# A change to a kernel

A Trainium2 kernel in raw Bass. Each change is traced through the code before it is run; then its result is given, and at the end why.

## The inputs

From the reference program:

~~~python
D_MODEL = 1024
BATCH = 1
SEQ = 256
DEPTH = 1
CTX_LEN = 256
GRID_W = 64
FOURIER_W = 512
FOURIER_GROUPS = 8
RWKV_W = D_MODEL - FOURIER_W
HEAD = 64
N_HEADS = RWKV_W // HEAD
N_DIR = 2
DECAY_RANK = 64
ICLR_RANK = 64
GATE_RANK = 128
D_FF = 2816
RWKV_PROJ_W = 3 * RWKV_W + N_DIR * DECAY_RANK + N_DIR * ICLR_RANK + GATE_RANK
PROJ_W = FOURIER_W + RWKV_PROJ_W
NORM_EPS = 1e-6
GN_EPS = 64e-5
KK_EPS = 1e-12
N_META = 16
Q_BLOCK = 128
EPS = 1e-6
A_HEADS = 8
A_HEAD_DIM = 64
A_QK_WIDTH = A_HEADS * 2 * A_HEAD_DIM
A_V_WIDTH = A_HEADS * 2 * A_HEAD_DIM
B_HEADS = 8
B_KV_HEADS = 2
B_GROUP = B_HEADS // B_KV_HEADS
B_HEAD_DIM = 128
B_Q_WIDTH = B_HEADS * B_HEAD_DIM
B_KV_WIDTH = B_KV_HEADS * B_HEAD_DIM
ROPE_THETA = 10000.0
SPLITS = (A_QK_WIDTH, A_QK_WIDTH, A_V_WIDTH, B_Q_WIDTH, B_KV_WIDTH, B_KV_WIDTH, D_MODEL, D_MODEL)
IN_WIDTH = sum(SPLITS)
N_EXPERTS = 16
EXPERT_FF = 512
CAPACITY_FACTOR = 2
_drawn_inputs = setup_inputs
def setup_inputs(seed=0):
    out = dict(first_inputs(seed))
    for name, value in second_inputs(seed + 1).items():
        if name != "x":
            out[name + "_2"] = value
    return out
def setup_inputs(seed=0):
    import zlib
    import numpy as np
    out = dict(_drawn_inputs(seed))
    spreads = {}
    factors = {'c_ctx': 2.788,
     'decay_w2': 8.0,
     'iclr_a2': 4.795,
     'k_k': 5.703,
     'k_a': 3.854,
     'gn_g': 5.808,
     'gn_b': 6.207,
     'fourier_g': 3.351,
     'ffn_conv_b': 4.426,
     'g_mix_2': 2.984,
     'lambda_q1_2': 8.0,
     'lambda_k1_2': 2.685,
     'g_subln_2': 4.588,
     'g_qnorm_2': 8.0,
     'g_knorm_2': 8.0,
     'g_ffn_2': 3.752}
    for name, (base, spread) in spreads.items():
        noise = np.random.default_rng([zlib.crc32(name.encode()), seed]).standard_normal(out[name].shape)
        drawn = base * np.exp(spread * noise) if base else spread * noise
        out[name] = jnp.asarray(drawn.astype(out[name].dtype))
    for name, factor in factors.items():
        out[name] = (out[name] * factor).astype(out[name].dtype)
    return out
~~~

## The kernel

This version passes the check below. Parts that the changes do not touch are left out, as marked.

~~~python
from contextlib import ExitStack
import math
import numpy as np
import concourse.bass as bass
from concourse import mybir
ALU = mybir.AluOpType
ACT = mybir.ActivationFunctionType
AX = mybir.AxisListType.X
F32 = mybir.dt.float32
P = 128
D = 1024
KD = D // P
TX = 256
TC = 256
TB = TX + TC
FW = 512
RW = 512
HEAD = 64
NJ = RW // P
C = 64
DFF = 2816
NG = DFF // P
GRID = 64
ROWS = TX // GRID
# ... lines 25 to 29 left out
L = META + TX
QC = ((0, 128), (128, 128), (256, 16))
AH = 8
# ... lines 33 to 45 left out
def constant_tables():
# ... lines 47 to 51 left out
    t["sign"] = np.where(i < 64, 1.0, -1.0)[:, None]
# ... lines 53 to 55 left out
    for d in range(2):
        before = (a < b) if d == 0 else (a > b)
        after = (a > b) if d == 0 else (a < b)
# ... lines 59 to 68 stand in the diff
    cc = np.arange(g)
    ang = 2 * np.pi * np.outer(cc, cc) / g
# ... lines 71 to 74 left out
    tt = np.arange(TX)
    ang = 2 * np.pi * (np.outer(tt, tt) % TX) / TX
    scale = 1.0 / math.sqrt(TX * g)
# ... lines 78 to 81 left out
    half, quarter = 64, 32
# ... lines 83 to 96 left out
    dist = np.abs(pos[:, None] - pos[None, :]).astype(float)
    dist[:META, :] = 0
    dist[:, :META] = 0
    for k, (q0, nq) in enumerate(QC):
# ... lines 101 to 105 left out
def placed(names_and_widths):
    at, out = 0, {}
# ... lines 108 to 125 left out
class Places:
    def __init__(self, tensor, start, end):
        self.tensor, self.at, self.end = tensor, start, end
    def take(self, *shape):
        n = int(np.prod(shape))
        v = self.tensor[:, self.at:self.at + n]
        self.at += n
        assert self.at <= self.end, (self.at, self.end)
        if len(shape) == 2:
            return v.rearrange("p (a b) -> p a b", a=shape[0])
        if len(shape) == 3:
            return v.rearrange("p (a b c) -> p a b c", a=shape[0], b=shape[1])
        if len(shape) == 4:
            return v.rearrange("p (a b c d) -> p a b c d", a=shape[0], b=shape[1], c=shape[2])
        return v
class Tally:
    def __init__(self, sem, start=0):
        self.sem, self.n = sem, start
    def __call__(self, instruction):
        instruction.then_inc(self.sem, 1)
        self.n = self.n + 1
    def wait(self, engine):
        engine.wait_ge(self.sem, self.n)
class Unit:
    def __init__(self, diff, head, tile, first_map, out_head):
        self.diff, self.head, self.tile = diff, head, tile
# ... lines 152 to 161 left out
def two_blocks(nc, dram, out):
    with ExitStack() as ctx:
        mem = ctx.enter_context(nc.sbuf_tensor("mem", [P, (nc.sbuf_usable_end - nc.sbuf_base) // 64 * 16 - 16], F32))
        ps = ctx.enter_context(nc.psum_tensor("ps", [P, 8, 512], F32))
        sems = {}
        def S(name):
            if name not in sems:
                sems[name] = ctx.enter_context(nc.semaphore(name))
            return sems[name]
        def bank(b):
            return ps[:, b, :]
        total = mem.shape[1]
# ... lines 174 to 185 left out
        tokens = whole.take(KD, TB)
        xres = tokens[:, :, TC:TB]
        arena = whole.at
        def cst(name):
            a, n = CONST[name]
            return consts[:, a:a + n]
        def prm(name, i=0, n=1):
            return params[:, PARAM[name] + i:PARAM[name] + i + n]
        ident = cst("ident")
# ... lines 195 to 200 left out
        kk = m1.take(NJ, TB)
# ... lines 202 to 214 left out
        assert at_cum.at == arena + 2 * KD * TB + NJ * TX + 3 * NJ * TB + NJ * TX
        spectrum = at_cum.take(2, NJ, 2 * P)
        mod_rows = at_cum.take(2, 512)
        at_y = Places(mem, at_cum.at + 1024 + 512 + 512 + 256, total)
        decay_w = at_y.take(RW)
        iclr_w = at_y.take(RW)
# ... lines 221 to 239 stand in the diff
        rw = mp.take(NJ, TX)
        bonus = mp.take(NJ, TX)
        ysq = mp.take(NJ, TX)
        t4 = mp.take(NJ, TX)
        mf = Places(mem, arena, total)
# ... lines 245 to 253 left out
        lam_s = m2.take(8)
# ... lines 255 to 268 left out
        V = m2.take(3, 10, P)
        oa, ob = va, ka
# ... lines 271 to 279 stand in the diff
            return late[:, a:a + n]
        me = Places(mem, expert_at, total)
        utok = me.take(3, D)
        sel = me.take(3, NE, SLOTS)
        xring = [me.take(WBLK) for _ in range(2)]
# ... lines 285 to 316 left out
        def load_block(sp, b, free=True):
# ... lines 318 to 320 left out
            sp.dma_start(ring[b % RING][:, 0:n], dram["weights"][b, :, 0:n]).then_inc(use[b % RING], 16)
# ... lines 322 to 327 left out
        NORMS = {"norm1": (0, 0), "four": (1, 8), "norm2": (2, 12), "final1": (3, 20), "gmix": (4, 28),
                 "gffn": (5, 36), "last": (6, 44)}
# ... lines 330 to 336 stand in the diff
                "kept_by_scalar": ("keys_kept", "values_kept", "A2_kept", "A2T_kept", "A4_kept", "inverse8_kept",
                               "M_kept", "MT_kept", "M2_kept", "M2T_kept", "M4_kept", "held_kept",
                               "removed_kept"),
                "kept_by_vector": ("gram0_kept", "gram1_kept", "A_kept", "Q0_kept", "Q1_kept", "Q2_kept",
                               "R1_kept", "R2_kept", "R3_kept")}
        def turns_of(name):
            return S([k for k, jobs in JOBS.items() if name in jobs][0])
        def turn(name, s, d):
            jobs = [jobs for jobs in JOBS.values() if name in jobs][0]
            return turns_of(name), s * (2 * len(jobs)) + (2 * jobs.index(name) + d + 1)
# ... lines 347 to 357 left out
        def _(sp):
# ... lines 359 to 383 left out
        def _(pe):
            mm = nc.tensor.matmul
# ... lines 386 to 471 left out
            for j in range(NJ):
# ... lines 473 to 477 left out
                mm(bank(4), cst("headones"), kk_sq[:, j % 2, :], start=True, stop=True).then_inc(S("kk_sums"), 1)
            pe.wait_ge(S("mixed_kept"), 2)
# ... lines 480 to 583 stand in the diff
            with pe.Fori(0, 4) as s:
# ... lines 585 to 632 left out
            for e in range(10):
                if n >= 4:
                    pe.wait_ge(S("V_kept"), n - 3)
                src = va[:, e, :] if e < 8 else vb[:, e - 8, :]
# ... lines 637 to 645 left out
            for e in range(10):
# ... lines 647 to 649 left out
                src = qb[:, e, :] if e < 8 else kb[:, e - 8, :]
                mm(bank(5 + e % 2)[:, 0:L], cst2("rotate"), src, start=True, stop=True).then_inc(S("qk_turned"), 1)
            def scores(n):
                un = units[n]
                q0, nq = QC[un.tile]
# ... lines 655 to 658 left out
                if n >= 2:
                    pe.wait_ge(S("scores_read"), n - 1)
# ... lines 661 to 666 left out
                last.then_inc(S("scores"), 1)
            def turn_weights(n):
                un = units[n]
                q0, nq = QC[un.tile]
                for m in range(un.maps):
                    w = un.first_map + m
                    pe.wait_ge(S("weights"), w + 1)
                    if w >= 2:
                        pe.wait_ge(S("weights_kept"), 2 * (w - 1))
# ... lines 676 to 682 stand in the diff
                un = units[n]
                for m in range(un.maps):
                    hd = un.out_head + m
                    pe.wait_ge(S("weights_kept"), 2 * (un.first_map + m + 1))
                    if hd >= 2:
                        pe.wait_ge(S("attended_kept"), hd - 1)
                    e = un.head if un.diff else 8 + un.head // 4
                    for t, (t0, nt) in enumerate(QC):
# ... lines 691 to 703 stand in the diff
                    pe.wait_ge(S("head_roots"), 10 + e)
                mm(bank(4)[:, 0:L], cst("ones"), sqq[e % 2], start=True, stop=True).then_inc(S("head_sums"), 1)
# ... lines 706 to 796 left out
        def bc(ap, *shape):
            return ap.to_broadcast(list(shape))
# ... lines 799 to 802 left out
        def by_pair(b, width):
            return bank(b)[:, 0:NJ * width].rearrange("p (j c) -> p j c", j=NJ)
        @block.scalar
        def _(act):
# ... lines 807 to 832 left out
            for j in range(19):
# ... lines 834 to 837 left out
                elif j < 16:
                    dst = r[:, j - 4, :] if j < 8 else k[:, j - 8, :] if j < 12 else v[:, j - 12, :]
# ... lines 840 to 864 left out
            for j in range(NJ + 1):
# ... lines 866 to 870 left out
                if j >= 1:
# ... lines 872 to 874 left out
                    A(root, bank(4), ACT.Sqrt, bias=KK_EPS).then_inc(S("kk_root"), 1)
# ... lines 876 to 878 left out
            def steps(s, outputs):
                at = lambda d: 2 * s + d + 1
                for d in range(2):
# ... lines 882 to 884 left out
                    A(EI[d], cum[:, d, :, bass.ds(t, C)], ACT.Exp, scale=LOG_DECAY).then_inc(S("decays"), 1)
                def keep(name, b, dst, *waits, scale=1.0):
                    for d in range(2):
                        act.wait_ge(*turn(name, s, d))
                        for w in waits:
                            act.wait_ge(*turn(w, s, d))
# ... lines 891 to 916 stand in the diff
                        t = s * C - TC if d == 0 else s * -C + (TB - C)
                        A(y[:, d, :, bass.ds(t, C)], by_pair(4 * d + 3, C), ACT.Copy).then_inc(S("y_kept"), 1)
                act.wait_ge(S("state_kept"), 4 * s + 4)
            act.wait_ge(S("sums_before"), 2)
            with act.Fori(0, 4) as s:
                steps(s, False)
            with act.Fori(4, 8) as s:
# ... lines 924 to 927 left out
            A(y[:, 1, :, :], four_chunks(6), ACT.Sqrt, scale=1.0 / HEAD, bias=GN_EPS).then_inc(S("var_root"), 1)
            norm("norm2", xres, sq2, KD, TX, 7, root, EPS, wait=lambda c: act.wait_ge(S("wout_taken"), c + 1))
            for c in range(KD):
                act.wait_ge(S("h2_scaled"), c + 1)
                A(h2[:, c, :], h2[:, c, :], ACT.Identity, bias=mod[:, 24 + c, 0:1]).then_inc(S("h2_ready"), 1)
# ... lines 933 to 935 left out
            for j in range(2 * NG):
# ... lines 937 to 939 left out
                dst = g[:, j, :] if j < NG else acc[:, j % 2, :]
                A(dst, bank(j % 4)[:, 0:TX], ACT.Identity, scale=prm("ffn_conv", 4 * 2 * NG + j),
                  bias=prm("ffn_b", j)).then_inc(S("ffn_mid"), 1)
# ... lines 943 to 947 left out
            for j in range(52):
                act.wait_ge(S("proj2"), j + 1)
                dst = (qa[:, j, :] if j < 8 else ka[:, j - 8, :] if j < 16 else va[:, j - 16, :] if j < 24
# ... lines 951 to 953 left out
            def head_norm(name, head, n, width=P):
                for e in range(n + 1):
                    if e < n:
                        if e >= 2:
                            act.wait_ge(S("head_sums"), HEAD_NORMS[name] + e - 1)
                        A(sqq[e % 2], head(e), ACT.Square).then_inc(S("head_squares"), 1)
                    if e >= 1:
# ... lines 961 to 963 left out
                        A(rt2, bank(4)[:, 0:L], ACT.Sqrt, scale=1.0 / width, bias=EPS).then_inc(S("head_roots"), 1)
# ... lines 965 to 967 left out
            A(lam_s[:, 2:4], lam_s[:, 0:2], ACT.Exp).then_inc(S("lam_exp"), 1)
            def exponentials(n):
# ... lines 970 to 983 stand in the diff
                q0, nq = QC[un.tile]
                for m in range(un.maps):
                    w = un.first_map + m
                    buf = WT[(un.out_head + m) % 2]
                    act.wait_ge(S("weights_turned"), w + 1)
                    if un.tile == 0 and un.out_head + m >= 2:
                        act.wait_ge(S("attended"), un.out_head + m - 1)
                    b = bank(4 + w % 2)
                    A(buf[:, 0:2, q0:q0 + nq], b[:, 0:2 * P].rearrange("p (t q) -> p t q", t=2)[:, :, 0:nq], ACT.Copy)\
                        .then_inc(S("weights_kept"), 1)
                    A(buf[0:16, 2, q0:q0 + nq], b[0:16, 2 * P:2 * P + nq], ACT.Copy).then_inc(S("weights_kept"), 1)
            def keep_attended(n):
                un = units[n]
                for m in range(un.maps):
                    hd = un.out_head + m
# ... lines 999 to 1011 stand in the diff
            act.wait_ge(S("logits_shifted"), 2)
            for rows, t0, t1 in ((P, 0, 2), (16, 2, 3)):
                A(aff[0:rows, t0:t1, :], logit[0:rows, t0:t1, :], ACT.Exp).then_inc(S("logits_exp"), 1)
            for c in range(KD):
# ... lines 1016 to 1018 left out
                A(utok[0:16, 2, c * P:(c + 1) * P], b[0:16, 2 * P:3 * P], ACT.Copy).then_inc(S("utok_kept"), 1)
            for i in range(NE // 2):
                act.wait_ge(S("selT"), i + 1)
                act.wait_ge(S("places_turned"), 1)
                A(selT[:, i, :], bank(5 + i % 2)[:, 0:L], ACT.Copy).then_inc(S("selT_kept"), 1)
            def keep_gathered(i):
                for half in range(2):
                    act.wait_ge(S("gathered"), 2 * i + half + 1)
# ... lines 1027 to 1047 left out
        def _(dve):
            V_ = nc.vector
            tt, stt, ts = V_.tensor_tensor, V_.scalar_tensor_tensor, V_.tensor_scalar
# ... lines 1051 to 1077 left out
            for q in range(12):
                n_seq = 1 if q < 4 else 2
                dst = r[:, q, :] if q < 4 else k[:, q - 4, :] if q < 8 else v[:, q - 8, :]
                dst = dst.rearrange("p (n t) -> p n t", n=n_seq)
                src = bank((q + 4) % 4)[:, 0:n_seq * TX].rearrange("p (n t) -> p n t", n=n_seq)
# ... lines 1083 to 1091 left out
            for j in range(NJ):
# ... lines 1093 to 1095 left out
                V_.reciprocal(rstd, root).then_inc(S("kk_recip"), 1)
                dve.wait_ge(S("kk_recip"), j + 1)
                tt(kk[:, j, :], kk[:, j, :], rstd, ALU.mult).then_inc(S("kk_unit"), 1)
            dve.wait_ge(S("kk_unit"), NJ)
            apply_norm("four", four, four, TX, root, rstd, lambda c: prm("fourier_g", c), "four_norm", NJ)
            for d in range(2):
                dve.wait_ge(S("lora_taken"), 16)
                for j in range(NJ):
                    x, o, keep = cum_before[:, d, j, :], cum[:, d, j, :], cst("keep%d" % d)
                    if d == 1:
                        x, o, keep = x[:, ::-1], o[:, ::-1], keep[:, ::-1]
                    last = V_.tensor_tensor_scan(o, keep, x, 0.0, ALU.mult, ALU.add)
                last.then_inc(S("sums"), 1)
            dve.wait_ge(S("proj"), 19)
# ... lines 1110 to 1148 stand in the diff
                        tt(Q[d], by_pair(4 * d + b, P), Q[d], ALU.add).then_inc(turns_of(name + "_kept"), 1)
# ... lines 1150 to 1156 stand in the diff
            with dve.Fori(0, 4) as s:
                steps(s, False)
            with dve.Fori(4, 8) as s:
                steps(s, True)
            n = Tally(S("mix_steps"))
            dve.wait_ge(S("y_kept"), 8)
            tt(y[:, 0, :, :], y[:, 0, :, :], y[:, 1, :, :], ALU.add).then_inc(S("y_sum"), 1)
            dve.wait_ge(S("mean_sums"), NJ)
            dve.wait_ge(S("y_sum"), 1)
            stt(out=y[:, 0, :, :], in0=four_chunks(2), scalar=-1.0 / HEAD, in1=y[:, 0, :, :], op0=ALU.mult,
                op1=ALU.add).then_inc(S("y_centred"), 1)
# ... lines 1168 to 1188 left out
            for j in range(2 * NG):
                dst = (g[:, j, :] if j < NG else acc[:, j % 2, :]).rearrange("p (r c) -> p r c", r=ROWS)
                src = bank(j % 4)[:, 0:TX].rearrange("p (r c) -> p r c", r=ROWS)
# ... lines 1192 to 1203 left out
            for c in range(KD):
                half, q = c // 4, c % 4
# ... lines 1206 to 1235 left out
            for e in range(10):
# ... lines 1237 to 1240 left out
                tt(sqq[e % 2], bank(5 + e % 2)[:, 0:L], cst2("rope_sin"), ALU.mult).then_inc(S("qk_sined"), 1)
                tt(qk(e), qk(e), cst2("rope_cos"), ALU.mult).then_inc(S("qk_cosined"), 1)
                dve.wait_ge(S("qk_sined"), e + 1)
                dve.wait_ge(S("qk_cosined"), e + 1)
                tt(qk(e), qk(e), sqq[e % 2], ALU.add).then_inc(S("qk_rotated"), 1)
            n = Tally(S("lam_steps"))
            dve.wait_ge(S("lam_exp"), 1)
            n(ts(lam_s[:, 4:5], lam_s[:, 2:3], -1.0, -LAM_INIT, ALU.mult, ALU.add))
            n.wait(dve)
            n(tt(lam_s[:, 5:6], lam_s[:, 3:4], lam_s[:, 4:5], ALU.add))
            n.wait(dve)
# ... lines 1252 to 1298 stand in the diff
                dve.wait_ge(S("branch_a"), j + 1)
                tt(ga[:, j, :], bank(j % 4)[:, 0:L], ga[:, j, :], ALU.mult).then_inc(S("branch_a_taken"), 1)
            n = Tally(S("branch_b_steps"))
# ... lines 1302 to 1307 left out
            for j in range(KD):
                dve.wait_ge(S("wout2"), j + 1)
                tt(H[:, j, :], bank(j % 4)[:, 0:L], H[:, j, :], ALU.add).then_inc(S("wout2_taken"), 1)
# ... lines 1311 to 1338 left out
            src = aff_e
            for _ in range((CAP - 1) // 8):
# ... lines 1341 to 1344 left out
                src = left
# ... lines 1346 to 1378 left out
            def pair(i):
# ... lines 1380 to 1382 left out
                for c in range(KD):
                    dve.wait_ge(S("spread"), i * KD + c + 1)
                    tt(H[:, c, :], bank(6 + c % 2)[:, 0:L], H[:, c, :], ALU.add).then_inc(S("added"), 1)
# ... lines 1386 to 1390 left out
        def _(pool):
# ... lines 1392 to 1397 left out
            pool.wait_ge(S("ka_rest"), 1)
            pool.wait_ge(S("kk_unit"), NJ)
# ... lines 1400 to 1406 stand in the diff
                    n(tt(T0[d], a, per_channel(prm("k_a", 0, NJ), NJ, C), ALU.mult))
                    n(tt(T1[d], a, kk[:, :, bass.ds(t, C)], ALU.mult))
                    n(G.tensor_copy(V0[d], v[:, :, bass.ds(t, C)]))
                    n.wait(pool)
                    n(tt(T0[d], T0[d], per_channel(ka_rest, NJ, C), ALU.add))
                    n.wait(pool)
                    n(tt(T0[d], T0[d], k[:, :, bass.ds(t, C)], ALU.mult))
                    n.wait(pool)
# ... lines 1415 to 1420 stand in the diff
                steps(s, False)
            with pool.Fori(4, 8) as s:
                steps(s, True)
            pool.wait_ge(S("state_kept"), 4 * 8)
            n = Tally(S("bonus_terms"))
            n(tt(t4, iclr[:, 0, :, TC:TB], iclr[:, 1, :, TC:TB], ALU.add))
# ... lines 1427 to 1503 left out
~~~

## The check

Each version is built for the chip and then run in the instruction-level simulator with its race detector on. The run must end, and the outputs must be finite and agree with the reference within bounds. A version can fail by a data race, a semaphore race, a deadlock, NaN or inf, wrong values, a read of memory that it has not written, or a refusal by the build. The simulator fills memory that was never written with NaN and refuses most reads of bytes that still belong to an earlier tile.

## Change 1, to the kernel above

~~~diff
--- before.py
+++ after.py
@@ -59,10 +59,11 @@
         t[f"diagT{d}"] = -1.0 * (same_head & same_8 & before)
         t[f"offT{d}"] = -1.0 * (same_head & ~same_8 & before)
         t[f"diag{d}"] = -1.0 * (same_head & same_8 & after)
-        ra, cb = a % 64, b % 64
+        wide = np.arange(2 * P)[None, :]
+        ra, cb = a % 64, wide % 64
         strict = (ra < cb) if d == 0 else (ra > cb)
         incl = strict | (ra == cb)
-        t[f"gram{d}"] = np.where(b < 64, strict, incl) * np.where(a < 64, 1.0, -1.0)
+        t[f"gram{d}"] = np.where(wide < P, strict & (a < 64), incl) * np.where(a < 64, 1.0, -1.0)
         tok = np.arange(TB) % C
         t[f"keep{d}"] = np.tile((tok != (0 if d == 0 else C - 1)).astype(float), (P, 1))
     g = FW // 8
@@ -221,19 +222,18 @@
         kk_sq = at_y.take(2, TB)
         ms = Places(mem, ring_at, ring_at + RING * WBLK)
         KB = [ms.take(NJ, 2, C) for _ in range(2)]
-        KR = [ms.take(NJ, 2, C) for _ in range(2)]
-        V0 = [ms.take(NJ, C) for _ in range(2)]
+        KR = [ms.take(NJ, 2, 2, C) for _ in range(2)]
+        RB = [ms.take(NJ, 2, C) for _ in range(2)]
         EC = [ms.take(NJ, C) for _ in range(2)]
         EP = [ms.take(NJ, C) for _ in range(2)]
         EI = [ms.take(NJ, C) for _ in range(2)]
-        T0 = [ms.take(NJ, C) for _ in range(2)]
-        T1 = [ms.take(NJ, C) for _ in range(2)]
-        GM = [ms.take(2, NJ, P) for _ in range(2)]
+        GM = [ms.take(NJ, 2, 2, C) for _ in range(2)]
         VU = [ms.take(NJ, P) for _ in range(2)]
         KBT = [ms.take(NJ, P) for _ in range(2)]
-        X = [ms.take(NJ, C) for _ in range(2)]
         Q = [ms.take(NJ, P) for _ in range(2)]
         B1, B2, B3, B4, B5 = ([ms.take(NJ, P) for _ in range(2)] for _ in range(5))
+        spare = [tokens[:, i, 0:TC].rearrange("p (j c) -> p j c", j=NJ) for i in range(KD)]
+        V0, X, T0, T1 = spare[0:2], spare[2:4], spare[4:6], spare[6:8]
         ST = [x.rearrange("p (j c) -> p j c", j=NJ) for x in (root, rstd)]
         EW = [x.rearrange("p (j c) -> p j c", j=NJ) for x in (wd, ad)]
         mp = Places(mem, arena + 16384, total)
@@ -271,9 +271,9 @@
         sqV = V.rearrange("p a b c -> p (a b c)")[:, 0:KD * L].rearrange("p (k t) -> p k t", k=KD)
         mx = Places(mem, arena - KD * TB, arena)
         sc = [mx.take(2, L) for _ in range(2)]
-        ee = [mx.take(2, L) for _ in range(2)]
+        ee = [mx.take(2, L) for _ in range(2)] + [Places(mem, arena + KD * L, total).take(2, L)]
         WT = [mx.take(3, L) for _ in range(2)]
-        stat = [mx.take(8) for _ in range(2)]
+        stat = [mx.take(8) for _ in range(3)]
         units = attention_units()
         def cst2(name):
             a, n = CONST2[name]
@@ -330,7 +330,7 @@
         HEAD_NORMS = {"qk": 0, "oa": 10}
         def norm_root(name):
             return S("norm_roots"), NORMS[name][0] + 1
-        JOBS = {"tiles_made": ("gram0", "gram1", "removals", "keys_turned", "values_turned", "A2",
+        JOBS = {"tiles_made": ("gram0", "gram1", "removalsT", "removals", "keys_turned", "values_turned", "A2",
                                "A2T", "A4", "Q1", "Q2", "inverse8", "M",
                                "MT", "M2", "M2T", "R1", "M4", "R2",
                                "R3", "held", "removed", "state_made"),
@@ -480,104 +480,82 @@
             norm_sums("four", squares_f, NJ, TX, 6)
             pe.wait_ge(*norm_root("four"))
             pe.wait_ge(S("kk_root"), NJ)
-            pe.wait_ge(S("state_zeroed"), 2)
+            pe.wait_ge(S("state_zeroed"), 6)
             def B(d, i):
                 return bank(4 * d + i)
             def steps(s, outputs):
                 at = lambda d: 2 * s + d + 1
-                cols = 2 * C if outputs else C
-                for p in range(2):
-                    for d in range(2):
-                        if p == 0:
-                            pe.wait_ge(S("keys_staged"), 7 * 2 * s + 7 * (d + 1))
-                            pe.wait_ge(S("reads_staged"), at(d))
-                            if outputs:
-                                pe.wait_ge(S("outs_staged"), at(d) - 8)
-                        for j in range(NJ):
-                            hp = slice(64 * p, 64 * p + 64)
-                            last = mm(B(d, p)[:, j * P:j * P + cols], KB[d][hp, j, :, :].rearrange("p a t -> p (a t)"),
-                                      KR[d][hp, j, :, :].rearrange("p a t -> p (a t)")[:, 0:cols], start=True, stop=True)
-                        last.then_inc(turns_of("gram%d" % p), 1)
-                for d in range(2):
-                    for j in range(NJ):
-                        for p in range(2):
-                            hp = slice(64 * p, 64 * p + 64)
-                            mm(B(d, 2)[hp, j * P:j * P + 64], KB[d][hp, j, 1, :], KR[d][hp, j, 0, :], start=True, stop=True)
-                            last = mm(B(d, 2)[hp, j * P + 64:j * P + P], KR[d][hp, j, 0, :], KB[d][hp, j, 1, :],
-                                      start=True, stop=True)
-                    last.then_inc(turns_of("removals"), 1)
-                for d in range(2):
-                    pe.wait_ge(*turn("gram0_kept", s, d))
-                    for j in range(NJ):
-                        last = nc.tensor.transpose(B(d, 3)[:, j * P:(j + 1) * P],
-                                                   KB[d][:, j, :, :].rearrange("p a t -> p (a t)"), ident)
-                    last.then_inc(turns_of("keys_turned"), 1)
-                for d in range(2):
-                    for j in range(NJ):
-                        last = nc.tensor.transpose(B(d, 0)[0:64, j * P:(j + 1) * P], V0[d][:, j, :], ident)
-                    last.then_inc(turns_of("values_turned"), 1)
-                def pairs(name, b, lhs, rhs, *waits):
+                cols = 2 * P if outputs else P
+                flat = lambda x: x.rearrange("p h c -> p (h c)")
+                def tiles(name, b, one, *waits):
                     for d in range(2):
                         for w in waits:
                             pe.wait_ge(*turn(w, s, d))
                         for j in range(NJ):
-                            last = mm(B(d, b)[:, j * P:(j + 1) * P], lhs[d][:, j, :], rhs[d][:, j, :], start=True, stop=True)
+                            last = one(d, j, B(d, b)[:, j * P:(j + 1) * P])
                         last.then_inc(turns_of(name), 1)
-                pairs("A2", 1, B1, B2, "gram1_kept", "A_kept")
-                pairs("A2T", 2, B2, B1)
-                for d in range(2):
-                    pe.wait_ge(*turn("A2_kept", s, d))
-                    pe.wait_ge(*turn("A2T_kept", s, d))
-                    pe.wait_ge(*turn("keys_kept", s, d))
-                    for j in range(NJ):
-                        last = mm(B(d, 3)[:, j * P:(j + 1) * P], B4[d][:, j, :], B3[d][:, j, :], start=True, stop=True)
-                    last.then_inc(turns_of("A4"), 1)
-                pairs("Q1", 0, B3, Q, "values_kept", "Q0_kept")
-                pairs("Q2", 1, B1, Q, "A4_kept", "Q1_kept")
-                for d in range(2):
-                    pe.wait_ge(*turn("Q2_kept", s, d))
-                    for j in range(NJ):
-                        last = nc.tensor.transpose(B(d, 2)[:, j * P:(j + 1) * P], Q[d][:, j, :], ident)
-                    last.then_inc(turns_of("inverse8"), 1)
-                pairs("M", 3, B5, B2, "inverse8_kept")
-                pairs("MT", 0, B2, B5)
-                pairs("M2", 1, B4, B3, "M_kept", "MT_kept")
-                pairs("M2T", 2, B3, B4)
-                pairs("R1", 3, B3, Q)
-                pairs("M4", 0, B5, B1, "M2_kept", "M2T_kept")
-                pairs("R2", 1, B1, Q, "R1_kept")
-                pairs("R3", 2, B2, Q, "M4_kept", "R2_kept")
+                def product(lhs, rhs):
+                    return lambda d, j, o: mm(o, lhs[d][:, j, :], rhs[d][:, j, :], start=True, stop=True)
+                for q in range(2):
+                    for d in range(2):
+                        if q == 0:
+                            pe.wait_ge(S("keys_staged"), s * 16 + 8 * (d + 1))
+                            pe.wait_ge(S("reads_staged"), 2 * at(d))
+                            if outputs:
+                                pe.wait_ge(S("outs_staged"), 2 * at(d) - 16)
+                        for j in (2 * q, 2 * q + 1):
+                            last = mm(B(d, q)[:, (j % 2) * 2 * P:(j % 2) * 2 * P + cols], flat(KB[d][:, j, :, :]),
+                                      KR[d][:, j, :, :, :].rearrange("p a h c -> p (a h c)")[:, 0:cols],
+                                      start=True, stop=True)
+                        last.then_inc(turns_of("gram%d" % q), 1)
+                tiles("removalsT", 2, lambda d, j, o: mm(o, flat(RB[d][:, j, :, :]), flat(KR[d][:, j, 0, :, :]),
+                                                         start=True, stop=True))
+                tiles("removals", 3, lambda d, j, o: mm(o, flat(KR[d][:, j, 0, :, :]), flat(RB[d][:, j, :, :]),
+                                                        start=True, stop=True))
+                tiles("keys_turned", 0, lambda d, j, o: nc.tensor.transpose(o, flat(KB[d][:, j, :, :]), ident),
+                      "gram0_kept", "gram1_kept")
+                tiles("values_turned", 1, lambda d, j, o: nc.tensor.transpose(o[0:64, :], V0[d][:, j, :], ident))
+                tiles("A2", 2, product(B1, B2), "A_kept")
+                tiles("A2T", 3, product(B2, B1))
+                tiles("A4", 0, product(B4, B3), "A2_kept", "A2T_kept", "keys_kept")
+                tiles("Q1", 1, product(B3, Q), "values_kept", "Q0_kept")
+                tiles("Q2", 2, product(B1, Q), "A4_kept", "Q1_kept")
+                tiles("inverse8", 3, lambda d, j, o: nc.tensor.transpose(o, Q[d][:, j, :], ident), "Q2_kept")
+                tiles("M", 0, product(B5, B2), "inverse8_kept")
+                tiles("MT", 1, product(B2, B5))
+                tiles("M2", 2, product(B4, B3), "M_kept", "MT_kept")
+                tiles("M2T", 3, product(B3, B4))
+                tiles("R1", 0, product(B3, Q))
+                tiles("M4", 1, product(B5, B1), "M2_kept", "M2T_kept")
+                tiles("R2", 2, product(B1, Q), "R1_kept")
                 for d in range(2):
                     for j in range(NJ):
                         for p in range(2):
-                            hp = slice(64 * p, 64 * p + 64)
-                            o = B(d, 3)[hp, j * C:(j + 1) * C]
-                            mm(o, KR[d][:, j, 0, :], ST[d][:, j, p * C:(p + 1) * C], start=True, stop=False)
-                            last = mm(o, GM[d][0:64, p, j, 0:C], VU[d][0:64, j, p * C:(p + 1) * C], start=False, stop=True)
+                            o = B(d, 3)[64 * p:64 * p + 64, j * C:(j + 1) * C]
+                            mm(o, KR[d][:, j, 0, p, :], ST[d][:, j, p * C:(p + 1) * C], start=True, stop=False)
+                            last = mm(o, GM[d][:, j, 0, p, :], VU[d][:, j, p * C:(p + 1) * C], start=False, stop=True)
                     last.then_inc(turns_of("held"), 1)
+                tiles("R3", 0, product(B2, Q), "M4_kept", "R2_kept")
                 for d in range(2):
                     pe.wait_ge(*turn("R3_kept", s, d))
                     pe.wait_ge(*turn("held_kept", s, d))
                     for j in range(NJ):
                         for p in range(2):
-                            last = mm(B(d, p)[64:128, j * C:(j + 1) * C], Q[d][:, j, p * C:(p + 1) * C], X[d][:, j, :],
-                                      start=True, stop=True)
+                            last = mm(B(d, 1 + p)[64:128, j * C:(j + 1) * C], Q[d][:, j, p * C:(p + 1) * C],
+                                      X[d][:, j, :], start=True, stop=True)
                     last.then_inc(turns_of("removed"), 1)
-                if outputs:
-                    for d in range(2):
-                        pe.wait_ge(*turn("removed_kept", s, d))
+                for d in range(2):
+                    pe.wait_ge(*turn("removed_kept", s, d))
+                    for j in range(NJ):
+                        last = mm(B(d, 0)[:, j * P:(j + 1) * P], KBT[d][:, j, :], VU[d][:, j, :], start=True, stop=True)
+                    last.then_inc(turns_of("state_made"), 1)
+                    if outputs:
                         for j in range(NJ):
                             for p in range(2):
-                                hp = slice(64 * p, 64 * p + 64)
-                                o = B(d, 3)[hp, j * C:(j + 1) * C]
-                                mm(o, VU[d][:, j, p * C:(p + 1) * C], GM[d][:, p, j, C:2 * C], start=True, stop=False)
-                                last = mm(o, ST[d][:, j, p * C:(p + 1) * C], KR[d][:, j, 1, :], start=False, stop=True)
+                                o = B(d, 3)[64 * p:64 * p + 64, j * C:(j + 1) * C]
+                                mm(o, VU[d][:, j, p * C:(p + 1) * C], GM[d][:, j, 1, p, :], start=True, stop=False)
+                                last = mm(o, ST[d][:, j, p * C:(p + 1) * C], KR[d][:, j, 1, p, :], start=False, stop=True)
                         last.then_inc(S("y_made"), 1)
-                for d in range(2):
-                    pe.wait_ge(*turn("removed_kept", s, d))
-                    for j in range(NJ):
-                        last = mm(B(d, 2)[:, j * P:(j + 1) * P], KBT[d][:, j, :], VU[d][:, j, :], start=True, stop=True)
-                    last.then_inc(turns_of("state_made"), 1)
                 pe.wait_ge(S("state_kept"), 4 * s + 4)
                 if outputs:
                     pe.wait_ge(S("y_kept"), at(1) - 8)
@@ -676,7 +654,7 @@
                     elif w == 0:
                         pe.wait_ge(S("qk_rotated"), 10)
                     for t, (t0, nt) in enumerate(QC):
-                        last = nc.tensor.transpose(bank(4 + w % 2)[0:nt, t * P:t * P + nq], ee[n % 2][0:nq, m, t0:t0 + nt],
+                        last = nc.tensor.transpose(bank(4 + w % 2)[0:nt, t * P:t * P + nq], ee[n % 3][0:nq, m, t0:t0 + nt],
                                                    ident[0:nq, 0:nq])
                     last.then_inc(S("weights_turned"), 1)
             def weigh_values(n):
@@ -691,13 +669,13 @@
                         last = mm(bank(6 + hd % 2)[:, 0:L], V[0:nt, t, e, :], WT[hd % 2][0:nt, t, :], start=t == 0,
                                   stop=t == 2)
                     last.then_inc(S("attended"), 1)
-            for n in range(len(units) + 2):
+            for n in range(len(units) + 3):
                 if n < len(units):
                     scores(n)
-                if 1 <= n <= len(units):
-                    turn_weights(n - 1)
-                if n >= 2 and units[n - 2].tile == 2:
-                    weigh_values(n - 2)
+                if 2 <= n <= len(units) + 1:
+                    turn_weights(n - 2)
+                if n >= 3 and units[n - 3].tile == 2:
+                    weigh_values(n - 3)
             for e in range(AH):
                 pe.wait_ge(S("head_squares"), 10 + e + 1)
                 if e >= 1:
@@ -891,26 +869,26 @@
                         A(dst[d], by_pair(4 * d + b, P), ACT.Copy, scale=scale).then_inc(turns_of(name + "_kept"), 1)
                 for d in range(2):
                     act.wait_ge(*turn("keys_turned", s, d))
-                    A(KBT[d], by_pair(4 * d + 3, P), ACT.Copy, scale=cst("sign")).then_inc(turns_of("keys_kept"), 1)
+                    A(KBT[d], by_pair(4 * d, P), ACT.Copy, scale=cst("sign")).then_inc(turns_of("keys_kept"), 1)
                 for d in range(2):
                     act.wait_ge(*turn("values_turned", s, d))
-                    A(VU[d][0:64, :, :], by_pair(4 * d, P)[0:64, :, :], ACT.Copy).then_inc(turns_of("values_kept"), 1)
-                keep("A2", 1, B3)
-                keep("A2T", 2, B4)
-                keep("A4", 3, B1, "Q0_kept")
-                keep("inverse8", 2, B2)
-                keep("M", 3, B3)
-                keep("MT", 0, B4)
-                keep("M2", 1, B1)
-                keep("M2T", 2, B5)
-                keep("M4", 0, B2)
+                    A(VU[d][0:64, :, :], by_pair(4 * d + 1, P)[0:64, :, :], ACT.Copy).then_inc(turns_of("values_kept"), 1)
+                keep("A2", 2, B3)
+                keep("A2T", 3, B4)
+                keep("A4", 0, B1, "Q0_kept")
+                keep("inverse8", 3, B2)
+                keep("M", 0, B3)
+                keep("MT", 1, B4)
+                keep("M2", 2, B1)
+                keep("M2T", 3, B5)
+                keep("M4", 1, B2)
                 for d in range(2):
                     act.wait_ge(*turn("held", s, d))
                     A(X[d], by_pair(4 * d + 3, C), ACT.Copy).then_inc(turns_of("held_kept"), 1)
                 for d in range(2):
                     act.wait_ge(*turn("removed", s, d))
                     A(VU[d][64:128, :, :].rearrange("p j (h c) -> p h j c", h=2),
-                      ps[64:128, 4 * d:4 * d + 2, 0:NJ * C].rearrange("p h (j c) -> p h j c", j=NJ), ACT.Copy).then_inc(turns_of("removed_kept"), 1)
+                      ps[64:128, 4 * d + 1:4 * d + 3, 0:NJ * C].rearrange("p h (j c) -> p h j c", j=NJ), ACT.Copy).then_inc(turns_of("removed_kept"), 1)
                 if outputs:
                     for d in range(2):
                         act.wait_ge(S("y_made"), at(d) - 8)
@@ -970,14 +948,14 @@
                 un = units[n]
                 nq = QC[un.tile][1]
                 act.wait_ge(S("maxima"), n + 1)
-                if n >= 2:
-                    p = units[n - 2]
+                if n >= 3:
+                    p = units[n - 3]
                     act.wait_ge(S("weights_turned"), p.first_map + p.maps)
                 scale = HEAD ** -0.5 if un.diff else P ** -0.5
                 for m in range(2):
                     src = sc[n % 2][0:nq, m, :] if un.diff else bank(2 * (n % 2) + m)[0:nq, 0:L]
-                    last = A(ee[n % 2][0:nq, m, :], src, ACT.Exp, scale=scale, bias=stat[n % 2][0:nq, 2 + m:3 + m],
-                             accum_out=stat[n % 2][0:nq, 4 + m:5 + m])
+                    last = A(ee[n % 3][0:nq, m, :], src, ACT.Exp, scale=scale, bias=stat[n % 3][0:nq, 2 + m:3 + m],
+                             accum_out=stat[n % 3][0:nq, 4 + m:5 + m])
                 last.then_inc(S("scores_read"), 1)
             def keep_weights(n):
                 un = units[n]
@@ -999,13 +977,13 @@
                     act.wait_ge(S("attended"), hd + 1)
                     dst = oa[:, hd, :] if un.diff else ob[:, hd - AH, :]
                     A(dst, bank(6 + hd % 2)[:, 0:L], ACT.Copy).then_inc(S("attended_kept"), 1)
-            for n in range(len(units) + 2):
+            for n in range(len(units) + 3):
                 if n < len(units):
                     exponentials(n)
-                if 1 <= n <= len(units):
-                    keep_weights(n - 1)
-                if n >= 2 and units[n - 2].tile == 2:
-                    keep_attended(n - 2)
+                if 2 <= n <= len(units) + 1:
+                    keep_weights(n - 2)
+                if n >= 3 and units[n - 3].tile == 2:
+                    keep_attended(n - 3)
             act.wait_ge(S("attended_kept"), 16)
             head_norm("oa", lambda e: oa[:, e, :], AH)
             norm("gffn", H, sqq8, KD, L, 7, rt2, EPS, wait=lambda c: act.wait_ge(S("wout2_taken"), c + 1))
@@ -1110,39 +1088,46 @@
             dve.wait_ge(S("four_norm"), NJ)
             for d in range(2):
                 V_.memset(ST[d], 0.0).then_inc(S("state_zeroed"), 1)
+                V_.memset(KR[d], 0.0).then_inc(S("state_zeroed"), 1)
+                V_.memset(VU[d][64:128, :, :], 0.0).then_inc(S("state_zeroed"), 1)
+            dve.wait_ge(S("state_zeroed"), 6)
             def steps(s, outputs):
                 at = lambda d: 2 * s + d + 1
-                cols = 2 * C if outputs else C
                 for d in range(2):
                     t = token_at(s, d, outputs)
                     dve.wait_ge(S("decays"), at(d))
                     last_token = EC[d][:, :, C - 1:C] if d == 0 else EC[d][:, :, 0:1]
                     tt(EW[d], bc(last_token, P, NJ, P), bc(cst("headones").rearrange("p (o c) -> p o c", o=1), P, NJ, P),
                        ALU.mult)
-                    tt(KR[d][:, :, 0, :], kk[:, :, bass.ds(t, C)], EP[d], ALU.mult).then_inc(S("reads_staged"), 1)
-                    if outputs:
-                        tt(KR[d][:, :, 1, :], r[:, :, bass.ds(t - TC, C)], EC[d], ALU.mult)\
-                            .then_inc(S("outs_staged"), 1)
-                for p in range(2):
+                    for p in range(2):
+                        hp = slice(64 * p, 64 * p + 64)
+                        tt(KR[d][hp, :, 0, p, :], kk[hp, :, bass.ds(t, C)], EP[d][hp, :, :], ALU.mult)\
+                            .then_inc(S("reads_staged"), 1)
+                        if outputs:
+                            tt(KR[d][hp, :, 1, p, :], r[hp, :, bass.ds(t - TC, C)], EC[d][hp, :, :], ALU.mult)\
+                                .then_inc(S("outs_staged"), 1)
+                na = 2 if outputs else 1
+                for q in range(2):
                     for d in range(2):
-                        dve.wait_ge(*turn("gram%d" % p, s, d))
-                        mask = bc(cst("gram%d" % d)[:, 0:cols].rearrange("p (o c) -> p o c", o=1), P, NJ, cols)
-                        tt(GM[d][:, p, :, 0:cols], by_pair(4 * d + p, P)[:, :, 0:cols], mask, ALU.mult)\
-                            .then_inc(turns_of("gram%d_kept" % p), 1)
-                for d in range(2):
-                    dve.wait_ge(*turn("removals", s, d))
-                    for dst, name, half in ((B1, "diagT%d", 0), (B5, "offT%d", 0), (B2, "diag%d", 1)):
-                        src = bank(4 * d + 2).rearrange("p (j h o c) -> p j h o c", j=NJ, h=2, o=1)[:, :, half, :, :]
-                        mask = cst(name % d).rearrange("p (o h c) -> p o h c", o=1, h=2)
-                        last = tt(dst[d].rearrange("p j (h c) -> p j h c", h=2), bc(src, P, NJ, 2, C),
-                                  bc(mask, P, NJ, 2, C), ALU.mult)
+                        dve.wait_ge(*turn("gram%d" % q, s, d))
+                        mask = bc(cst("gram%d" % d)[:, 0:na * P].rearrange("p (o c) -> p o c", o=1), P, 2, na * P)
+                        tt(GM[d][:, 2 * q:2 * q + 2, 0:na, :, :].rearrange("p j a h c -> p j (a h c)"),
+                           bank(4 * d + q).rearrange("p (j c) -> p j c", j=2)[:, :, 0:na * P], mask, ALU.mult)\
+                            .then_inc(turns_of("gram%d_kept" % q), 1)
+                for d in range(2):
+                    dve.wait_ge(*turn("removalsT", s, d))
+                    for dst, name, b in ((B1, "diagT%d", 2), (B5, "offT%d", 2), (B2, "diag%d", 3)):
+                        if b == 3:
+                            dve.wait_ge(*turn("removals", s, d))
+                        last = tt(dst[d], by_pair(4 * d + b, P), bc(cst(name % d).rearrange("p (o c) -> p o c", o=1), P, NJ, P),
+                                  ALU.mult)
                     last.then_inc(turns_of("A_kept"), 1)
                 for d in range(2):
                     dve.wait_ge(*turn("A_kept", s, d))
                     tt(Q[d], B1[d], bc(ident.rearrange("p (o c) -> p o c", o=1), P, NJ, P), ALU.add)\
                         .then_inc(turns_of("Q0_kept"), 1)
                 before = "Q0_kept"
-                for name, b in (("Q1", 0), ("Q2", 1), ("R1", 3), ("R2", 1), ("R3", 2)):
+                for name, b in (("Q1", 1), ("Q2", 2), ("R1", 0), ("R2", 2), ("R3", 0)):
                     for d in range(2):
                         dve.wait_ge(*turn(name, s, d))
                         dve.wait_ge(*turn(before, s, d))
@@ -1150,7 +1135,7 @@
                     before = name + "_kept"
                 for d in range(2):
                     dve.wait_ge(*turn("state_made", s, d))
-                    tt(ST[d], by_pair(4 * d + 2, P), ST[d], ALU.add).then_inc(S("state_kept"), 1)
+                    tt(ST[d], by_pair(4 * d, P), ST[d], ALU.add).then_inc(S("state_kept"), 1)
                 dve.wait_ge(S("state_kept"), 4 * s + 2)
                 for d in range(2):
                     tt(ST[d], ST[d], EW[d], ALU.mult).then_inc(S("state_kept"), 1)
@@ -1252,47 +1237,49 @@
             biased = Tally(S("biased"))
             maxed = Tally(S("maxed"))
             weighed = Tally(S("weigh_steps"))
-            def maxima(n):
-                un = units[n]
-                nq = QC[un.tile][1]
-                dve.wait_ge(S("scores"), n + 1)
-                both = ps[0:nq, 2 * (n % 2):2 * (n % 2) + 2, 0:L]
-                st = stat[n % 2]
-                if n >= 2:
+            def maxima_and_weights(n):
+                un, old = (units[n] if n < len(units) else None), (units[n - 2] if n >= 2 else None)
+                if un:
+                    nq = QC[un.tile][1]
+                    st = stat[n % 3]
+                    dve.wait_ge(S("scores"), n + 1)
+                    both = ps[0:nq, 2 * (n % 2):2 * (n % 2) + 2, 0:L]
+                    if un.diff:
+                        slope = 2.0 ** (-8.0 * (un.head + 1) / AH)
+                        dist = bc(cst2("dist%d" % un.tile)[0:nq, :].rearrange("p (o t) -> p o t", o=1), nq, 2, L)
+                        if n >= 2:
+                            dve.wait_ge(S("scores_read"), n - 1)
+                        biased(stt(out=sc[n % 2][0:nq, :, :], in0=dist, scalar=-slope * HEAD ** 0.5, in1=both,
+                                   op0=ALU.mult, op1=ALU.add))
+                        both = sc[n % 2][0:nq, :, :]
+                if old:
+                    oq = QC[old.tile][1]
+                    so, e = stat[(n - 2) % 3], ee[(n - 2) % 3]
                     dve.wait_ge(S("scores_read"), n - 1)
-                if un.diff:
-                    slope = 2.0 ** (-8.0 * (un.head + 1) / AH)
-                    dist = bc(cst2("dist%d" % un.tile)[0:nq, :].rearrange("p (o t) -> p o t", o=1), nq, 2, L)
-                    biased(stt(out=sc[n % 2][0:nq, :, :], in0=dist, scalar=-slope * HEAD ** 0.5, in1=both,
-                               op0=ALU.mult, op1=ALU.add))
-                    biased.wait(dve)
-                    both = sc[n % 2][0:nq, :, :]
-                maxed(V_.tensor_reduce(st[0:nq, 0:2], both, AX, ALU.max))
-                maxed.wait(dve)
-                ts(st[0:nq, 2:4], st[0:nq, 0:2], -(HEAD ** -0.5 if un.diff else P ** -0.5), None, ALU.mult)\
-                    .then_inc(S("maxima"), 1)
-            def weights(n):
-                un = units[n]
-                nq = QC[un.tile][1]
-                st, e = stat[n % 2], ee[n % 2]
-                dve.wait_ge(S("scores_read"), n + 1)
-                weighed(V_.reciprocal(st[0:nq, 6:8], st[0:nq, 4:6]))
-                weighed.wait(dve)
-                if un.diff:
-                    weighed(tt(st[0:nq, 7:8], st[0:nq, 7:8], lam_s[0:nq, 5:6], ALU.mult))
-                    weighed(ts(e[0:nq, 0, :], e[0:nq, 0, :], st[0:nq, 6:7], None, ALU.mult))
+                    weighed(V_.reciprocal(so[0:oq, 6:8], so[0:oq, 4:6]))
+                if un:
+                    if un.diff:
+                        biased.wait(dve)
+                    maxed(V_.tensor_reduce(st[0:nq, 0:2], both, AX, ALU.max))
+                if old:
                     weighed.wait(dve)
-                    stt(out=e[0:nq, 0, :], in0=e[0:nq, 1, :], scalar=st[0:nq, 7:8], in1=e[0:nq, 0, :], op0=ALU.mult,
+                    if old.diff:
+                        weighed(tt(so[0:oq, 7:8], so[0:oq, 7:8], lam_s[0:oq, 5:6], ALU.mult))
+                        weighed(ts(e[0:oq, 0, :], e[0:oq, 0, :], so[0:oq, 6:7], None, ALU.mult))
+                    else:
+                        for m in range(2):
+                            ts(e[0:oq, m, :], e[0:oq, m, :], so[0:oq, 6 + m:7 + m], None, ALU.mult)\
+                                .then_inc(S("weights"), 1)
+                if un:
+                    maxed.wait(dve)
+                    ts(st[0:nq, 2:4], st[0:nq, 0:2], -(HEAD ** -0.5 if un.diff else P ** -0.5), None, ALU.mult)\
+                        .then_inc(S("maxima"), 1)
+                if old and old.diff:
+                    weighed.wait(dve)
+                    stt(out=e[0:oq, 0, :], in0=e[0:oq, 1, :], scalar=so[0:oq, 7:8], in1=e[0:oq, 0, :], op0=ALU.mult,
                         op1=ALU.add).then_inc(S("weights"), 1)
-                else:
-                    for m in range(2):
-                        ts(e[0:nq, m, :], e[0:nq, m, :], st[0:nq, 6 + m:7 + m], None, ALU.mult)\
-                            .then_inc(S("weights"), 1)
-            for n in range(len(units) + 1):
-                if n < len(units):
-                    maxima(n)
-                if n >= 1:
-                    weights(n - 1)
+            for n in range(len(units) + 2):
+                maxima_and_weights(n)
             dve.wait_ge(S("sub_gain"), 1)
             head_norm("oa", lambda e: oa[:, e, :], AH, lambda e: sub_gain)
             for j in range(KD):
@@ -1400,7 +1387,7 @@
             pool.wait_ge(S("proj"), 19)
             def steps(s, outputs):
                 at = lambda d: 2 * s + d + 1
-                n = Tally(S("keys_staged"), s * 14)
+                n = Tally(S("keys_staged"), s * 16)
                 for d in range(2):
                     t = token_at(s, d, outputs)
                     a = iclr[:, d, :, bass.ds(t, C)]
@@ -1415,6 +1402,9 @@
                     pool.wait_ge(S("decays"), at(d))
                     n(tt(KB[d][:, :, 0, :], T0[d], EI[d], ALU.mult))
                     n(tt(KB[d][:, :, 1, :], T1[d], EI[d], ALU.mult))
+                    n.wait(pool)
+                    between = cst("headones").rearrange("p (o h c) -> p o h c", o=1, h=2)
+                    n(tt(RB[d], bc(KB[d][:, :, 1:2, :], P, NJ, 2, C), bc(between, P, NJ, 2, C), ALU.mult))
                 n.wait(pool)
                 pool.wait_ge(*turn("values_turned", s, 1))
             with pool.Fori(0, 4) as s:
~~~

### Trace

1. The hunks in order.
- Constants: `gram{d}` grows from 128 to 256 columns, with a new mask formula.
- Scan buffers: `KR` becomes (NJ,2,2,C), `RB` is new, and `GM` is re-shaped. `V0`, `X`, `T0`, `T1` move to `tokens[:, i, 0:TC]`.
- Attention buffers: a third `ee` at `arena + KD * L`, and a third `stat`.
- `JOBS["tiles_made"]`: `removalsT` is added before `removals`.
- PE `steps`: new banks, full-height matmuls, a changed order of held/R3 and of state_made/y, and new wait counts.
- PE attention: weights lag by 2 units and values by 3; `ee[n % 3]`.
- ACT `steps`: new bank numbers. ACT attention: the same lags.
- DVE: six memsets, per-head `KR` writes, masks per pair of j, new banks, `maxima_and_weights`.
- Pool: 8 increments of `keys_staged` per direction, with the `RB` product.

2. Gram mask. `wide < P` selects a=0, giving `strict & (a < 64)`; otherwise `incl`, with sign -1 for rows 64 and up. Does anything need the lower rows of a=0? The held matmul now contracts all 128 rows of `GM[d][:, j, 0, p, :]` with `VU`, so zeros there are required and supplied. `VU[64:128]` is zeroed before step 0, so no NaN meets those zeros. Closed.

3. Space of the scan buffers. `KR` adds 2·512 floats and `RB` 2·512. Four pairs of 256 leave the ring, 2048 floats, and `GM` stays at 1024 each. The net change is zero. `mx` holds 1088 + 1088 + 1632 + 24 = 3832 of 4096 floats. What lies at `arena + KD*L` stands in left-out lines, as does the layout that absorbs the 256 or more extra constant floats.

4. Gram product. `KR[d][hp, :, a, p, :]` is written only for its own head, and the memset supplies the other half; `state_zeroed` reaches 6 and PE waits for 6. Two j per bank at stride 256 fill 512 floats, within the one bank that the Trainium skill's PSUM page allows. DVE reads the same layout. The counts are 2 `reads_staged` per direction, waited as `2 * at(d)`. For `outs_staged` at s=4, d=0: 2·9−16=2, which is right.

5. `keys_staged`. Per direction the increments are T0, T1, V0, T0 add, T0 mult, KB0, KB1 and RB: 8. PE waits s·16+8 and s·16+16, and the start is s·16. `RB` is masked by `headones`, so both removal products are block-diagonal and match the masks. Pool waits for `values_turned` of d=1, issued after every PE read of `KB`, `RB` and `V0`; the tensor-engine page says matmuls complete in program order. Closed.

6. `tiles_made` is one counter, and `turn` computes `s * (2 * len(jobs)) + 2 * index + d + 1`. Does PE issue in the listed order? The list is gram0 0, gram1 1, removalsT 2, removals 3, keys_turned 4, values_turned 5, A2 6, A2T 7, A4 8, Q1 9, Q2 10, inverse8 11, M 12, MT 13, M2 14, M2T 15, R1 16, M4 17, R2 18, R3 19, held 20, removed 21, state_made 22. PE now issues `tiles("R2", 2, ...)`, then the held loop ending `last.then_inc(turns_of("held"), 1)`, and only then `tiles("R3", 0, product(B2, Q), "M4_kept", "R2_kept")`. The order disagrees at indices 19 and 20.

7. Numbers for s=0. After R2 the counter is 38. Held d=0 and d=1 raise it to 39 and 40; R3 raises it to 41 and 42. DVE waits `turn("R3", 0, 0)` = 39 and `turn("R3", 0, 1)` = 40, both met by held. Its other wait, `turn("R2_kept", ...)`, is met by its own R2 add. So DVE may run `tt(Q[d], by_pair(4 * d + b, P), Q[d], ALU.add)` with b=0 with no R3 matmul complete.

8. Does another wait order them? PE R3 for d=0 waits for `M4_kept` and `R2_kept`; DVE's R3 add waits for `R2_kept` too. One signal releases both. PE writes bank 0 and reads `Q[0]` as its moving operand, while DVE reads bank 0 and writes `Q[0]`. Nothing orders either pair. The PSUM page says such a same-bank access of two engines is a collision, and bank 0 may still hold R1. The same holds in bank 4 for d=1.

9. Could it be a hang instead? ACT waits for held at 41 and 42, which R3 supplies, late but harmlessly. `removed` waits for `R3_kept` and `held_kept`, both of which arrive. The total per step is 46 increments, as `turn` counts them, and no cycle forms. All increments come from PE in order, so the counter itself is not contested.

10. Remaining bank reuse. keys_turned in bank 0 waits for both gram keeps; A2 in bank 2 waits for `A_kept`; A4 in bank 0 waits for `keys_kept`. M in bank 0 follows `A4_kept`, awaited by Q2. R1 in bank 0 follows M's keep, awaited by M2. removed in banks 1 and 2 follows `M4_kept` and `R2_kept`. These close.

11. State against outputs, s=4 to 7. PE increments `state_made` for d, then issues y matmuls that read `ST[d][:, j, p * C:(p + 1) * C]`. DVE waits only for `state_made` before `tt(ST[d], by_pair(4 * d, P), ST[d], ALU.add)`, which overwrites `ST[d]`. Formerly y was issued before state_made, so that count covered it. Now no wait on `y_made` stands before the DVE write: a second unordered pair, met later.

12. Attention. `ee[n % 3]` is rewritten after `weights_turned` of unit n−3, and `sc[n % 2]` after `scores_read` of n−2. In `maxima_and_weights` the reciprocal waits for `scores_read` at n−1, which is unit n−2 finished. The tallies are awaited before their dependents. PE and ACT share the lags 2 and 3. No fault in the printed lines.

13. Ranking. The R3/held swap is met at the first scan step and leaves the DVE add unordered with the PE product on both bank 0 and `Q`, whatever the timing. The `ST` overwrite follows at s=4. Values would also be wrong if the run continued, but the race detector should report first. The forecast is a data race at R3.

Verdict before the run: it fails with a data race (chance of passing: 2 in 100).

### Result

The version failed with a data race.

~~~text
RaceCondition: Single-core race (core 0)
READ(mem) without proper synchronization with prior op WRITE(mem) which is DVE instruction #104, but this READ is only synchronized with DVE instructions through #102.
Prior Instruction I-5614 : DVE TensorTensor wait:S[kept_by_vector]>=R[DVE_tmp_5611] out=[dt.float32@mem_set+9728:[[53200, 128], [1, 512]]] in=[dt.float32@ps_set:[[4096, 128], [1, 512]], dt.float32@mem_set+9728:[[53200, 128], [1, 512]]] op=AluOpType.add  update:S[kept_by_vector]++1
Current Instruction I-1008 :  PE Matmult wait:S[kept_by_vector]>=R[PE_tmp_1005] out=[dt.float32@ps_set:[[4096, 128], [1, 128]]] in=[dt.float32@mem_set+9728:[[53200, 128], [1, 128]], dt.float32@mem_set+11776:[[53200, 128], [1, 128]]] start_tensor_calc=True stop_tensor_calc=True tile_size=(128, 128) tile_position=(0, 0) 
~~~

## Trying a fix

Steps 6 to 8 found it: I-5614 is the DVE R3 add on `Q[0]` (mem 9728) and bank 0; I-1008 is the R3 product reading `Q[0]` and `B2[0]` (11776). `JOBS` must list held before R3. The DVE must also await `y_made`, mending step 11.

~~~diff
--- before.py
+++ after.py
@@ -334,5 +334,5 @@
                                "A2T", "A4", "Q1", "Q2", "inverse8", "M",
                                "MT", "M2", "M2T", "R1", "M4", "R2",
-                               "R3", "held", "removed", "state_made"),
+                               "held", "R3", "removed", "state_made"),
                 "kept_by_scalar": ("keys_kept", "values_kept", "A2_kept", "A2T_kept", "A4_kept", "inverse8_kept",
                                "M_kept", "MT_kept", "M2_kept", "M2T_kept", "M4_kept", "held_kept",
@@ -1136,4 +1136,6 @@
                 for d in range(2):
                     dve.wait_ge(*turn("state_made", s, d))
+                    if outputs:
+                        dve.wait_ge(S("y_made"), at(d) - 8)
                     tt(ST[d], by_pair(4 * d, P), ST[d], ALU.add).then_inc(S("state_kept"), 1)
                 dve.wait_ge(S("state_kept"), 4 * s + 2)
~~~

With held at index 20 and R3 at 21 of the unchanged 23 jobs, the s=0 waits become 39 and 40 for held, 41 and 42 for R3, as PE issues them. `y_made` reaches `at(d) - 8` before anything PE awaits from the state add, so no cycle forms; it also covers the y reads of `KR` and `GM`. The remaining risk is the left-out layout, likely the tokens, the larger constants or the third `ee`. Chance of passing: 80 in 100.

The patched version passed the check.

The pass bears out the new job order, which again matches the order in which PE issues the groups. The `y_made` wait rests on the code, since no run tested it alone, and the patched version was not run on a chip. The patch cures both faults. The overlap of each direction's state add with its own y matmuls, which it removes, was itself the race of step 11, since the add writes the `ST[d]` that those matmuls read. The forecast's "held at index 20 and R3 at 21" is false: they are 19 and 20. "must also await `y_made`" is too strong: issuing y before `state_made`, as formerly, would also serve.

## Why change 1 failed

The deciding rule comes from the code: a wait for a count computed from the list covers its job only if, in issue order, that job's increment falls within the count. In the kernel before the change, PE issued R3 before `held`, as the list says. The change moved `held` ahead of R3 and left R3 ahead of `held` in the list, so the counts for R3 were met by `held`.

The second rule, for step 11's pair: a count covers only reads issued before its increment. A chip would be harmed too: `Q` can gain stale bank contents. The PSUM page also makes simultaneous PE and DVE access to one bank and quadrant an error.

The trace in hindsight. The forecast before the first run was right, and steps 6 to 8 decided it. Step 3 left the place of the third `ee` and the room for the constants to left-out lines; the patched version keeps both and passed. Step 11's second fault was not reached by the failing run. The patched version closes it with a wait for `y_made`, which is 1 for s=4, d=0.

To carry over. When a change reorders matmul groups whose waits are computed from a list of names, compare the issue order with that list name by name. When a group moves behind the increment that used to cover it, check what now protects its operands.
